# A change to a kernel

A Trainium2 kernel in raw Bass. Each change is traced through the code before it is run; then its result is given, and at the end why.

## The inputs

From the reference program:

~~~python
D_MODEL = 1024
BATCH = 1
SEQ = 512
DEPTH = 1
N_MEM = 256
Q_BLOCK = 128
RMS_EPS = 1e-6
NEG_INF = -1e30
ROPE_THETA = 10000.0
POS_OFFSET_MAX = 1024
DIFF_HEADS = 8
DIFF_HALF_DIM = 32
DIFF_V_DIM = 2 * DIFF_HALF_DIM
DIFF_QK_WIDTH = DIFF_HEADS * 2 * DIFF_HALF_DIM
DIFF_WIDTH = DIFF_HEADS * DIFF_V_DIM
MLA_HEADS = 8
MLA_Q_RANK = 256
MLA_KV_RANK = 128
MLA_NOPE_DIM = 64
MLA_ROPE_DIM = 32
MLA_QK_DIM = MLA_NOPE_DIM + MLA_ROPE_DIM
MLA_V_DIM = 64
MLA_WIDTH = MLA_HEADS * MLA_V_DIM
MIX_WIDTH = DIFF_WIDTH + MLA_WIDTH
IN_SPLITS = (DIFF_QK_WIDTH,
             2 * DIFF_QK_WIDTH,
             2 * DIFF_QK_WIDTH + DIFF_WIDTH,
             2 * DIFF_QK_WIDTH + DIFF_WIDTH + MLA_Q_RANK,
             2 * DIFF_QK_WIDTH + DIFF_WIDTH + MLA_Q_RANK + MLA_KV_RANK)
IN_PROJ_WIDTH = IN_SPLITS[-1] + MLA_ROPE_DIM
MEM_HEADS = 4
MEM_HEAD_DIM = 128
MEM_WIDTH = MEM_HEADS * MEM_HEAD_DIM
N_GROUPS = 4
EXPERTS_PER_GROUP = 8
N_EXPERTS = N_GROUPS * EXPERTS_PER_GROUP
def setup_inputs(seed=0):
    out = dict(first_inputs(seed))
    for name, value in second_inputs(seed + 1).items():
        if name != "x":
            out[name + "_2"] = value
    return out
def setup_inputs(seed=0):
    import zlib
    import numpy as np
    out = dict(_drawn_inputs(seed))
    spreads = {}
    factors = {'diff_lambda_q2': 3.245,
     'diff_lambda_k2': 7.009,
     'norm_cross_g': 8.0,
     'norm_mem_g': 5.101,
     'b_group_router': 5.846,
     'b_expert_router': 3.158,
     'ln_mix_2': 3.029,
     'ln_ffn_2': 2.937,
     'ln_mem_2': 8.0,
     'gdn_norm_2': 5.245,
     'swa_sinks_2': 35.524,
     'ln_kv_2': 8.0}
    for name, (base, spread) in spreads.items():
        noise = np.random.default_rng([zlib.crc32(name.encode()), seed]).standard_normal(out[name].shape)
        drawn = base * np.exp(spread * noise) if base else spread * noise
        out[name] = jnp.asarray(drawn.astype(out[name].dtype))
    for name, factor in factors.items():
        out[name] = (out[name] * factor).astype(out[name].dtype)
    return out
~~~

## The kernel

This version passes the check below. Parts that the changes do not touch are left out, as marked.

~~~python
import math
from collections import defaultdict
from contextlib import ExitStack
import concourse.bass as bass
import numpy as np
from concourse import mybir
F32 = mybir.dt.float32
F32R = mybir.dt.float32r
I32 = mybir.dt.int32
U32 = mybir.dt.uint32
ALU = mybir.AluOpType
ACT = mybir.ActivationFunctionType
AX_X = mybir.AxisListType.X
P = 128
S = 512
D = 1024
KT = D // P
QT = S // P
NMEM = 256
EPS = 1e-6
NEG = -1e30
DIFF_HEADS, DIFF_HALF, DIFF_V = 8, 32, 64
MLA_HEADS, MLA_NOPE, MLA_ROPE, MLA_V = 8, 64, 32, 64
MLA_QK = MLA_NOPE + MLA_ROPE
MEM_HEADS, MEM_DH1, MEM_DH2 = 4, 128, 64
# ... lines 26 to 33 stand in the diff
GDN_W = GDN_HEADS * GDN_D
CONV_K = 4
SWA_HEADS, SWA_KV, SWA_DH, SWA_ROT = 12, 2, 64, 16
D_FF = 2816
FF_TILES = D_FF // P
FF_PARTS = (8, 7, 7)
RING, SPLIT, BANKS = 6, 3, 2
CONST = {}
# ... lines 42 to 48 stand in the diff
C_INV_MLA, C_SIGN_MLA, C_INV_SWA, C_SIGN_SWA, C_TOKEN, C_EPS = range(6)
VEC = {}
_w = 0
for _n, _k in (("norm_mix", KT), ("norm_cross", KT), ("norm_mem", KT), ("norm_ffn", KT), ("ln_mem", KT),
               ("ln_mix0", KT), ("ln_mix1", KT), ("ln_ffn0", KT), ("ln_ffn1", KT), ("ln_kv", KT),
               ("ln_final", KT), ("mla_q", 2), ("mla_kv", 1), ("mla_out", 4), ("diff_out", 1),
               ("gdn_norm", 1), ("conv", 18 * CONV_K), ("sinks", SWA_HEADS), ("lam", 4 * DIFF_HALF),
# ... lines 56 to 69 left out
BASE = {}
# ... lines 71 to 76 left out
STAGE_OF = {_s[0]: _s for _s in STAGES}
TILE = [_s for _s in STAGES for _ in range(_s[1])]
class Events:
# ... lines 80 to 86 left out
    def done(self, ins, name, label=None, by=1):
        ins.then_inc(self.sem(name), by)
        self.count[name] = self.count.get(name, 0) + by
        if label is not None:
            self.seen[name, label] = self.count[name]
    def wait(self, eng, name, value):
        if self.waited.get((id(eng), name), 0) < value:
            eng.wait_ge(self.sem(name), value)
            self.waited[id(eng), name] = value
    def need(self, eng, name, label):
        self.wait(eng, name, self.plan[name, label])
    def step(self, eng, ins, name, label=None):
        self.done(ins, name, label)
        self.wait(eng, name, self.count[name])
MARKS = []
def program(nc, a, plan, stop=None):
    with ExitStack() as ctx:
        ev = Events(nc, ctx, plan)
        done, need, step = ev.done, ev.need, ev.step
        at = [16512]
        def place(name, shape, dt, where=None):
            size = int(np.prod(shape[1:])) * 4
            off = at[0] if where is None else where
            if where is None:
                at[0] += -(-size // 32) * 32
            return nc.alloc_sbuf_tensor_at(name, shape, dt, offset=off), off
        X, _ = place("x", [P, KT, S], F32)
        AR, ar_at = place("split_acts", [P, 32, S], F32R)
        AF, _ = place("split_acts_as_f32", [P, 32, S], F32, ar_at)
        WRAW, _ = place("w_raw", [P, RING, 1024], F32)
        WH, _ = place("w_high", [P, SPLIT, 1024], F32R)
        WL, _ = place("w_low", [P, SPLIT, 1024], F32R)
        H, _ = place("h", [P, 8, S], F32)
# ... lines 120 to 126 stand in the diff
        COLI, _ = place("columns_as_int", [P, 96], I32, col_at)
        COLU, _ = place("columns_as_uint", [P, 96], U32, col_at)
        ps = [ctx.enter_context(nc.psum_tensor(f"ps{i}", [P, 512], F32)) for i in range(8)]
        ps_lin, ps_s, ps_t, ps_o, ps_m = ps[0:2], ps[2:4], ps[4:6], ps[6], ps[7]
        def const(name, rows=P):
            o, w = CONST[name]
            return CB[0:rows, o:o + w]
        def col(i, rows=slice(0, P)):
            o = CONST["cols"][0] + i
            return CB[rows, o:o + 1]
        def vec(name, i=0, n=1, rows=slice(0, P)):
# ... lines 138 to 146 stand in the diff
        evacuated = [ctx.enter_context(nc.semaphore(f"evacuated{i}")) for i in range(BANKS)]
        def wait_evac(eng, t):
            eng.wait_ge(evacuated[t % BANKS], t // BANKS + 1)
        def wait_stage_evac(eng, name, upto=None):
            last = BASE[name] + (STAGE_OF[name][1] if upto is None else upto) - 1
            for t in (last - 1, last):
                if t >= BASE[name]:
                    wait_evac(eng, t)
        def wait_products(eng, name):
            eng.wait_ge(tile_done, BASE[name] + STAGE_OF[name][1])
        def segment_end(t):
            return MOE_AT if t < MOE_AT else N_TILES
        def split_high(act, t):
            _, _, kt, m, _ = TILE[t]
# ... lines 161 to 163 left out
            act.activation(WH[:, t % SPLIT, 0:kt * m], WRAW[:, t % RING, 0:kt * m],
                           ACT.Copy).then_inc(high_ready, 1)
        def split_low(dve, t):
            _, _, kt, m, _ = TILE[t]
            dve.wait_ge(high_ready, t + 1)
            dve.tensor_tensor(WL[:, t % SPLIT, 0:kt * m], WRAW[:, t % RING, 0:kt * m],
                              WH[:, t % SPLIT, 0:kt * m].bitcast(F32), ALU.subtract).then_inc(low_ready, 1)
        AHEAD = SPLIT - 1
        class Linear:
            def __init__(self, name, high, low, ready, take_act=None, take_dve=None, before=None):
                self.name, self.high, self.low, self.ready = name, high, low, ready
                self.take_act, self.take_dve, self.before = take_act, take_dve, before
                _, self.nt, self.kt, self.m, self.n = STAGE_OF[name]
                self.base = BASE[name]
            def tensor(self, pe):
                for j in range(self.nt):
# ... lines 180 to 184 left out
                    w = slice(0, self.kt * self.m)
                    wh = WH[:, t % SPLIT, w].rearrange("p (k m) -> p k m", m=self.m)
                    wl = WL[:, t % SPLIT, w].rearrange("p (k m) -> p k m", m=self.m)
                    for k in range(self.kt):
# ... lines 189 to 192 left out
                        last = pe.matmul(out, wl[:, k, :], self.high(k), start=False, stop=(k == self.kt - 1))
                    last.then_inc(tile_done, 1)
# ... lines 195 to 221 left out
        def taker(dest, waits=None):
            def take(act, j, t, out):
# ... lines 224 to 226 left out
                act.copy(dest(j), out).then_inc(evacuated[t % BANKS], 1)
            return take
        def add_to_x(dve, j, t, out):
            dve.wait_ge(tile_done, t + 1)
            dve.tensor_tensor(X[:, j, :], X[:, j, :], out, ALU.add).then_inc(evacuated[t % BANKS], 1)
# ... lines 232 to 236 left out
        class Norm:
            def __init__(self, name, kt, width, src, gain, dst, high, low, wait_src, wait_dst=None, scale=1.0 / D,
# ... lines 239 to 259 left out
            def scalar(self, act):
                w = self.width
                if not self.roots_of:
                    ev.wait(act, "ld_const", 16)
# ... lines 264 to 309 left out
            def tensor(self, pe):
                claim(pe)
                if not self.roots_of:
# ... lines 313 to 316 left out
                    for i in range(self.columns):
                        last = pe.matmul(ps_m[:, i:i + 1], self.total[:, i * P:(i + 1) * P], ones_col,
# ... lines 319 to 321 left out
                for i in range(self.columns):
                    last = pe.matmul(ps_m[:, i * P:(i + 1) * P], ROOTS[:, i:i + 1].to_broadcast([P, P]), ident,
# ... lines 324 to 360 left out
        class Transposes:
# ... lines 362 to 365 left out
            def tensor(self, pe):
                if self.wait_first:
                    self.wait_first(pe)
                for g, (blocks, _, waits) in enumerate(self.groups):
# ... lines 370 to 376 left out
                    last = None
                    for b, (src, at_) in enumerate(blocks):
                        rows = src.shape[0]
                        wid = src.shape[1]
                        last = pe.transpose(ps_t[n % 2][0:wid, at_:at_ + rows], src, ident[0:rows, 0:rows])
# ... lines 382 to 392 left out
        class Attention:
# ... lines 394 to 425 left out
            def pe_turn(self, pe, n):
# ... lines 427 to 433 left out
                for b in range(nb):
                    last = pe.transpose(ps_t[u % 2][:, b * P:(b + 1) * P], src[:, b * P:(b + 1) * P], ident)
                done(last, "turn_pe", u)
            def pe_values(self, pe, h):
# ... lines 438 to 444 left out
                rows, plan_ = self.pv(h)
                for lhs, (slot, src, q0, q1), first, lastk in plan_:
                    last = pe.matmul(ps_o[rows, q0:q1], lhs, self.turned[h % 2][:, slot, src:src + q1 - q0],
# ... lines 448 to 484 left out
            def act_out(self, act, h):
                g = self.h0 + h
                rows, _ = self.pv(h)
# ... lines 488 to 553 left out
        class HeadNorm:
# ... lines 555 to 560 left out
            def tensor(self, pe):
                n = self.parts
                claim(pe)
                for k in range(self.tiles):
                    need(pe, "hn_act", (self.name, "sq", k))
                    for i in range(QT):
                        c = (k * QT + i) * n
                        last = pe.matmul(ps_m[:, c:c + n], SC[:, k % 2, i * P:(i + 1) * P], self.members,
# ... lines 569 to 571 left out
                for k in range(self.tiles):
                    if k >= 2:
                        need(pe, "hn_dve", (self.name, k - 2))
                    for i in range(QT):
                        for r in range(n):
                            c, w = 4 + (k * QT + i) * n + r, P // n
                            last = pe.matmul(self.bank(k)[r * w:(r + 1) * w, i * P:(i + 1) * P],
# ... lines 579 to 603 left out
        def load_waits(eng, *names):
            for n in names:
                ev.wait(eng, "ld_" + n, 16)
        lam_v = VEC["lam"][0]
        def early_vector(dve):
            load_waits(dve, "const", "vec", "pos", "posc")
# ... lines 610 to 634 left out
        class Angles:
            def __init__(self, name, pos, inv, sign, cos, sin, wait):
                self.name, self.pos, self.inv, self.sign = name, pos, inv, sign
                self.cos, self.sin, self.wait = cos, sin, wait
            def tensor(self, pe):
                pass
            def vector(self, dve):
                st = lambda ins, label=None: step(dve, ins, "angle_dve", label)
                self.wait(dve)
# ... lines 644 to 660 left out
                st(dve.tensor_scalar(self.sin, self.sin, self.sign, None, ALU.mult), (self.name, "table"))
# ... lines 662 to 666 left out
        class Rope:
            def __init__(self, name, tiles, rows, perm, cos, sin, waits):
# ... lines 669 to 699 left out
        fl.append(Angles("mla", GI[:, 16, :], col(C_INV_MLA), col(C_SIGN_MLA), cos_m, sin_m,
                         lambda e: load_waits(e, "pos")))
        n_mix = Norm("mix", KT, S, x_tile, lambda k: vec("norm_mix", k), h_tile, hi, lo,
                     lambda e: load_waits(e, "x", "const", "vec"))
# ... lines 704 to 714 left out
        def causal_pv(v, heads_per_tile=2):
            def pv(h):
                rows = slice(64 * (h % 2), 64 * (h % 2) + 64)
# ... lines 718 to 730 left out
        n_cq = Norm("cq", 2, S, lambda k: g(12 + k), lambda k: vec("mla_q", k), lambda k: g(12 + k),
                    lambda k: AR[:, k, :], lambda k: AR[:, 2 + k, :], lambda e: wait_stage_evac(e, "in"),
# ... lines 733 to 755 left out
        def spread_kpe(act):
            need(act, "rope_dve", ("mla_q", MLA_HEADS))
            need(act, "turn_act", mla_v.t0 + MLA_HEADS - 1)
            for h in range(MLA_HEADS):
                done(act.copy(AF[64:96, 24 + h, :], G[64:96, 2, :]), "mla_act", "keys")
# ... lines 761 to 785 left out
        mh = AR[:, 16:20, :].rearrange("p k (a s) -> p (k a) s", a=2)
        ml = AR[:, 20:24, :].rearrange("p k (a s) -> p (k a) s", a=2)
        n_mem = Norm("mem", KT, NMEM, lambda k: raw1[:, k, :], lambda k: vec("norm_mem", k),
                     lambda k: raw1[:, k, :], lambda k: mh[:, k, :], lambda k: ml[:, k, :],
                     lambda e: (load_waits(e, "mem"), last_head(mla)(e)))
        n_mem.sq = n_mem.total = H[:, 0:4, :].rearrange("p k s -> p (k s)")
        n_mem.wait_src = lambda e: (load_waits(e, "mem"), need(e, *n_mo.ready(3)), need(e, *s_diff.ready(3)))
# ... lines 793 to 800 left out
        cross = Attention("cross", MEM_HEADS, "full", MEM_DH1 ** -0.5,
                          lambda h, i, r: (G[:, 4 + h, i * P:(i + 1) * P], mk[:, h, :]),
                          lambda i: NMEM, probs4, (AF[:, 16:18, :], AF[:, 18:20, :]),
                          lambda h: (slice(0, P), [(G[:, 12 + j, h * P:(h + 1) * P], (j, 0, 0, S), j == 0, j == 1)
# ... lines 805 to 814 left out
        GU32, _ = place("g_as_uint", [P, 24, S], U32, g_at)
        RW = G[:, 0, 0:KT * 36].rearrange("p (k c) -> p k c", c=36)
# ... lines 817 to 821 left out
        HOT = G[:, 2, 0:256].rearrange("p (t k e) -> p t k e", k=2, e=32)
        BOTH = G[:, 2, 256:384].rearrange("p (t e) -> p t e", e=32)
        BEG, NBF, END, NBI, POS, JUNK = (G[:, 3, 32 * k:32 * k + 32] for k in range(6))
        NBI = GI[:, 3, 96:128]
        DEST = G[:, 3, 256:264]
        DESTI, DBLK, DROW = (GI[:, 3, 264 + 8 * k:272 + 8 * k] for k in range(3))
        FBLK, FROW = G[:, 3, 288:296], G[:, 3, 296:304]
# ... lines 829 to 836 stand in the diff
            claim(pe)
            for i in range(QT):
                for k in range(KT):
                    need(pe, "norm_dve", ("ffn", "h", k))
                    last = pe.matmul(ps_m[:, i * 36:(i + 1) * 36], H[:, k, i * P:(i + 1) * P], RW[:, k, :],
                                     start=(k == 0), stop=(k == KT - 1))
            done(last, "route_pe", "logits")
            need(pe, "route_dve", "both")
            for i in range(QT):
                for j in range(i + 1):
                    pe.matmul(ps_m[:, 32 * i:32 * i + 32], const("upper") if j == i else const("ones"),
                              BOTH[:, j, :], start=(j == 0), stop=(j == i))
            for j in range(QT):
                last = pe.matmul(ps_m[:, 128:160], const("ones"), BOTH[:, j, :], start=(j == 0), stop=(j == QT - 1))
            done(last, "route_pe", "ranks")
# ... lines 852 to 858 left out
        def router_vector(dve):
            st = lambda ins, label=None: step(dve, ins, "route_dve", label)
            ts, tt = dve.tensor_scalar, dve.tensor_tensor
            load_waits(dve, "router")
            st(dve.memset(GL[:, :, :], -3e38))
            need(dve, "route_pe", "logits")
            for i in range(QT):
                st(tt(LG[:, i, :], ps_m[:, i * 36:(i + 1) * 36], vec("router_b", 0, 36), ALU.add))
            st(dve.tensor_copy(GL[:, :, 0:4], LG[:, :, 0:4]))
            for i in range(QT):
# ... lines 869 to 871 left out
                st(ts(TOP[:, i, 48:52], iota[:, 0:4], TOP[:, i, 36:37], None, ALU.is_equal))
                st(ts(SEL[:, i, :], LG[:, i, 4:12], TOP[:, i, 48:49], None, ALU.mult))
                for q in range(1, 4):
                    st(dve.scalar_tensor_tensor(out=SEL[:, i, :], in0=LG[:, i, 4 + 8 * q:12 + 8 * q],
                                                scalar=TOP[:, i, 48 + q:49 + q], in1=SEL[:, i, :],
                                                op0=ALU.mult, op1=ALU.add))
                st(dve.max(TOP[:, i, 16:24], SEL[:, i, :]))
                st(dve.max_index(TOPU[:, i, 24:32], TOP[:, i, 16:24], SEL[:, i, :]))
                st(ts(TOP[:, i, 32:33], TOP[:, i, 0:1], -1.0, None, ALU.mult))
                st(ts(TOP[:, i, 33:34], TOP[:, i, 16:17], -1.0, None, ALU.mult), ("neg", i))
                st(dve.tensor_copy(TOP[:, i, 38:40], TOPU[:, i, 24:26]))
                st(ts(TOP[:, i, 37:38], TOP[:, i, 36:37], float(PER_GROUP), None, ALU.mult))
                st(ts(TOP[:, i, 38:40], TOP[:, i, 38:40], TOP[:, i, 37:38], None, ALU.add))
                for q in range(2):
                    st(ts(HOT[:, i, q, :], iota[:, 0:32], TOP[:, i, 38 + q:39 + q], None, ALU.is_equal))
                st(tt(BOTH[:, i, :], HOT[:, i, 0, :], HOT[:, i, 1, :], ALU.add), "both")
            for i in range(QT):
                need(dve, "route_act", ("exp", i))
                st(dve.reciprocal(TOP[:, i, 44:45], TOP[:, i, 34:35]))
                st(ts(TOP[:, i, 45:46], TOP[:, i, 35:36], 1.0, None, ALU.add))
                st(dve.reciprocal(TOP[:, i, 46:47], TOP[:, i, 45:46]))
                st(tt(WTS[:, i, 0:1], TOP[:, i, 44:45], TOP[:, i, 46:47], ALU.mult))
# ... lines 894 to 900 stand in the diff
            st(ts(BEG, BEG, float(SLOTS), None, ALU.mult))
            for i in range(QT):
                st(tt(POS, BEG, ps_m[:, 32 * i:32 * i + 32], ALU.add), "ranks_read")
                for q in range(2):
# ... lines 905 to 913 stand in the diff
            st(dve.scalar_tensor_tensor(out=FROW, in0=FROW, scalar=float(NBC), in1=FBLK, op0=ALU.mult, op1=ALU.add))
# ... lines 915 to 921 stand in the diff
            st(dve.tensor_reduce(G[0:1, 19, 64:64 + NBC], table, AX_X, ALU.add))
            st(ts(BLK_E, G[0:1, 19, 64:64 + NBC], float(N_EXPERTS - 1), None, ALU.min))
            st(dve.tensor_copy(N_BLK, END[0:1, 31:32]), "plan")
        fl.append(On(tensor=router_tensor, scalar=router_scalar, vector=router_vector))
        rows_out = Transposes("rows", [
            ([(H[:, 4 * half + c, i * P:(i + 1) * P], c * P) for c in range(4)],
             (g(4 + 2 * i + half), lambda b: b[:, :]), None) for i in range(QT) for half in range(2)],
            wait_first=lambda e: need(e, "norm_dve", ("ffn", "h", KT - 1)))
        fl.append(rows_out)
        msem = lambda n: ctx.enter_context(nc.semaphore(n))
        m_load = [msem(f"m_load{p}") for p in range(6)]
        m_high, m_low, m_done = msem("m_high"), msem("m_low"), msem("m_done")
# ... lines 934 to 946 stand in the diff
        WLM = AR[:, 20:32, :].rearrange("p (q k) s -> p q (k s)", k=2)
# ... lines 948 to 954 stand in the diff
                sp.wait_ge(m_low, 6 * b + p + 1)
                sp.dma_start(WRAW[:, p, :], a["w_experts"][bass.ds(e, 1), p, :, :].rearrange("a p n -> (a p) n")
# ... lines 957 to 976 stand in the diff
            act.wait_ge(m_done, 6 * b + p + 1)
            act.activation(whm(p), WRAW[:, p, :], ACT.Copy).then_inc(m_high, 1)
        def moe_low(dve, b, p):
# ... lines 980 to 1000 stand in the diff
            need(pe, "turn_act", rows_out.t0 + 2 * QT - 1)
# ... lines 1002 to 1035 stand in the diff
            with act.Fori(0, cnt) as b:
                act.activation(ROOTS[:, 63:64], col(C_EPS), ACT.Silu)
                for p in range(EARLY, PIECES):
                    moe_high(act, b, p)
# ... lines 1040 to 1054 stand in the diff
        def moe_vector(dve):
            cnt = n_blocks(dve)
            dve.sem_inc(m_low, 6)
            for p in range(EARLY):
                moe_low(dve, 0, p)
            x_split_low(dve, 0)
            with dve.Fori(0, cnt) as b:
                for p in range(EARLY, PIECES):
                    moe_low(dve, b, p)
# ... lines 1064 to 1090 stand in the diff
            ev.wait(pool, "st_rows", 16 * QT)
            cnt = n_blocks(pool)
# ... lines 1093 to 1121 stand in the diff
        def combine_vector(dve):
            for i in range(QT):
                ev.wait(dve, f"ld_y{i}", 32)
                step(dve, dve.tensor_scalar(YG(i, 0), YG(i, 0), WTS[:, i, 0:1], None, ALU.mult), "comb_dve")
                step(dve, dve.scalar_tensor_tensor(out=YG(i, 0), in0=YG(i, 1), scalar=WTS[:, i, 1:2],
                                                   in1=YG(i, 0), op0=ALU.mult, op1=ALU.add),
                     "comb_dve", ("sum", i))
                for q in range(2):
                    need(dve, "comb_pe", (i, q))
                    xs = X[:, 4 * q:4 * q + 4, i * P:(i + 1) * P]
                    done(dve.tensor_tensor(xs, xs, ps_s[q][:, :].rearrange("p (c t) -> p c t", t=P), ALU.add),
                         "comb_dve", ("x", i, q))
        def combine_tensor(pe):
            for i in range(QT):
                need(pe, "comb_dve", ("sum", i))
                for q in range(2):
                    if i:
                        need(pe, "comb_dve", ("x", i - 1, q))
                    for c in range(4):
                        k = 4 * q + c
                        last = pe.transpose(ps_s[q][:, c * P:(c + 1) * P], YG(i, 0)[:, k * P:(k + 1) * P], ident)
                    done(last, "comb_pe", (i, q))
# ... lines 1144 to 1154 left out
        mh2 = AR[:, 24:28, :].rearrange("p k (a s) -> p (k a) s", a=2)
        ml2 = AR[:, 28:32, :].rearrange("p k (a s) -> p (k a) s", a=2)
        n_mem2 = Norm("mem2", KT, NMEM, lambda k: raw1[:, k, :], lambda k: vec("ln_mem", k),
                      lambda k: raw1[:, k, :], lambda k: mh2[:, k, :], lambda k: ml2[:, k, :],
                      lambda e: (load_waits(e, "mem2"), moe_through(e)), wait_dst=x_final1)
# ... lines 1160 to 1176 left out
        def gdn_act(act, j, t, out):
            act.wait_ge(tile_done, t + 1)
            if j < N_CONV:
# ... lines 1180 to 1183 left out
                act.copy(cbuf(j)[:, PAD:PAD + S], out).then_inc(evacuated[t % BANKS], 1)
            elif j < N_CONV + GDN_HEADS:
                act.activation(AF[:, 16 + j - N_CONV, :], out, ACT.Silu).then_inc(evacuated[t % BANKS], 1)
            else:
                act.copy(AF[:, 22 + j - N_CONV - GDN_HEADS, :], out).then_inc(evacuated[t % BANKS], 1)
# ... lines 1189 to 1219 left out
        def gates_vector(dve):
            st = lambda ins, label=None: step(dve, ins, "gate_dve", label)
            r = slice(0, GDN_HEADS)
            ts = dve.tensor_scalar
# ... lines 1224 to 1302 left out
            st(dve.tensor_tensor(BG, BG, COL[:, 48:72], ALU.mult), "cols")
# ... lines 1304 to 1319 left out
        LT, TT, RR, UU, INT = (heads_of(W4, q * GDN_W) for q in range(5))
# ... lines 1321 to 1332 left out
        def six(pe, banks, lhs, rhs, name, label, waits=lambda q: None, more=None):
            for q, (h0, h1) in enumerate(halves):
                waits(q)
                for h in range(h0, h1):
                    out = pair(banks, q)[:, h - h0, :]
                    last = pe.matmul(out, lhs(h), rhs(h), start=True, stop=more is None)
                    if more:
                        last = pe.matmul(out, more[0](h), more[1](h), start=False, stop=True)
                done(last, name, (label, q))
        def gdn_tensor(pe):
            N = "gdn_pe"
            for c in range(QT):
# ... lines 1345 to 1356 left out
                for q, (h0, h1) in enumerate(halves):
                    for h in range(h0, h1):
                        last = pe.transpose(pair(bank_b, q)[:, h - h0, :], TT[:, h, :], ident)
                    done(last, N, ((c, "Lt"), q))
                need(pe, "gdn_dve", (c, "intra", 1))
                for q, (h0, h1) in enumerate(halves):
                    need(pe, "gdn_act", (c, "Lt", q))
                    for h in range(h0, h1):
                        last = pe.transpose(pair(bank_b, q)[:, h - h0, :], UU[:, h, :], ident)
# ... lines 1366 to 1495 left out
        def swiglu(l, n, following):
            fl.append(n)
            for p, width in enumerate(FF_PARTS):
                name = f"gu{l}{p}"
                ready = {}
                def take_act(act, j, t, out, name=name, width=width, p=p):
                    i, up = j // 2, j % 2
                    if not up:
# ... lines 1504 to 1506 left out
                        act.activation(H[:, i % 2, :], out, ACT.Silu).then_inc(evacuated[t % BANKS], 1)
# ... lines 1508 to 1533 left out
        fl.append(Angles("swa", GI[:, 16, :], col(C_INV_SWA), col(C_SIGN_SWA), cos_s, sin_s,
                         lambda e: load_waits(e, "pos2")))
# ... lines 1536 to 1540 left out
        fl.append(Rope("swa_k", [g(0), g(1)], P, const("perm_swa"), cos_s, sin_s,
# ... lines 1542 to 1547 left out
        fl.append(Rope("swa_q", [g(5 + k) for k in range(6)], P, const("perm_swa"), cos_s, sin_s,
                       lambda e: wait_stage_evac(e, "swaq")))
        per_kv = SWA_HEADS // SWA_KV
        def swa_scores(h, i, r):
            rows = out_rows(h)
            return G[rows, 5 + h // 2, i * P:(i + 1) * P], G[rows, h // per_kv, max(i - 1, 0) * P:(i + 1) * P]
# ... lines 1554 to 1579 left out
        def load_tile(sp, t):
            name, _, kt, m, _ = TILE[t]
            if t >= RING:
                sp.wait_ge(low_ready, t - RING + 1)
            sp.dma_start(WRAW[:, t % RING, 0:kt * m], a["w_" + name][t - BASE[name]]).then_inc(w_loaded[t % RING], 16)
# ... lines 1585 to 1589 left out
        def _(sp):
            done(sp.dma_start(CB[:, :], a["consts"]), "ld_const", by=16)
            done(sp.dma_start(VB[:, :], a["vectors"]), "ld_vec", by=16)
            done(sp.dma_start(X[:, :, :], a["x_t"]), "ld_x", by=16)
            for t in range(MOE_AT):
                load_tile(sp, t)
            for i in range(QT):
                need(sp, "turn_act", rows_out.t0 + 2 * i + 1)
                done(sp.dma_start(rows_h[i * P:(i + 1) * P, :],
                                  G[:, 4 + 2 * i:6 + 2 * i, :].rearrange("p k s -> p (k s)")), "st_rows", by=16)
            moe_sync(sp)
            for t in range(MOE_AT, min(last_tile + 2, N_TILES)):
                load_tile(sp, t)
            cuts[stop or "final"][1](sp)
            done(sp.dma_start(a["out"], X[:, :, :]), "st_out", by=16)
            ev.wait(sp, "st_out", 16)
        @block.gpsimd
# ... lines 1607 to 1612 stand in the diff
            need(pool, *n_mem.ready(KT - 1))
            done(pool.dma_start(raw1, a["mem2_t"]), "ld_mem2", by=16)
            moe_gpsimd(pool)
            if not stop or stop not in ("moe", "first"):
                gdn_gpsimd(pool)
                need(pool, "gdn_dve", (QT - 1, "S"))
                done(pool.dma_start(GI[:, 16, :], a["pos2"].partition_broadcast(P)), "ld_pos2", by=16)
        @block.tensor
        def _(pe):
            load_waits(pe, "const")
# ... lines 1623 to 1627 left out
        def _(act):
# ... lines 1629 to 1631 left out
        def _(dve):
            for stage in fl:
                stage.vector(dve)
    return ev.seen
def _feature_major(x):
    return np.ascontiguousarray(x.T.reshape(-1, P, x.shape[0]).transpose(1, 0, 2))
def _tiles(w, cols):
    k = w.shape[0] // P
    return np.ascontiguousarray(
        np.stack([w[:, c].reshape(k, P, len(c)).transpose(1, 0, 2).reshape(P, k * len(c)) for c in cols]))
def _blocks(n, width=P, at=0):
    return [np.arange(at + i * width, at + (i + 1) * width) for i in range(n)]
def _constants():
    p, f = np.arange(P)[:, None], np.arange(P)[None, :]
    c = {"ident": p == f, "upper": p < f, "lower": p > f, "incl": p >= f, "ones": p + f >= 0,
         "causal": np.where(f <= p, 0.0, NEG), "prev": np.where(f > p, 0.0, NEG),
         "blk64": p // 64 == f // 64}
    rope = np.where(f >= 64, 64 + (f - 64 + 16) % 32, -1)
    c["perm_mla"] = (p == rope) & (f >= 64) & (f < 96)
    d = f % 64
    c["perm_swa"] = (p == f - d + (d + SWA_ROT // 2) % SWA_ROT) & (d < SWA_ROT)
# ... lines 1653 to 1659 stand in the diff
    cols[:, C_INV_MLA] = np.where((q >= 64) & (q < 96), 10000.0 ** (-(2.0 * (r % 16)) / 32), 0)
    cols[:, C_SIGN_MLA] = np.where(r < 16, -1, 1)
    e = q % 64
    cols[:, C_INV_SWA] = np.where(e < 16, 500000.0 ** (-(2.0 * (e % 8)) / 16), 0)
    cols[:, C_SIGN_SWA] = np.where(e < 8, -1, 1)
    cols[:, C_TOKEN] = q
    cols[:, C_EPS] = EPS
    c["cols"] = cols
    return np.ascontiguousarray(np.concatenate([np.asarray(c[n], np.float32) for n in CONST], axis=1))
def _vectors(i):
    col = lambda v: v.reshape(-1, P).T
    row = lambda v: np.broadcast_to(v.reshape(1, -1), (P, v.size))
    few = lambda v: np.concatenate([v.reshape(-1, 1), np.zeros((P - v.size, 1), v.dtype)])
    v = {"norm_mix": col(i["norm_mix_g"]), "norm_cross": col(i["norm_cross_g"]), "norm_mem": col(i["norm_mem_g"]),
         "norm_ffn": col(i["norm_ffn_g"]), "ln_mem": col(i["ln_mem_2"]), "ln_kv": col(i["ln_kv_2"]),
         "ln_final": col(i["ln_final_2"]), "mla_q": col(i["mla_q_norm_g"]), "mla_kv": col(i["mla_kv_norm_g"]),
         "mla_out": col(i["mla_out_g"]), "diff_out": np.concatenate([i["diff_out_g"].reshape(-1, 1)] * 2),
         "gdn_norm": col(i["gdn_norm_2"]), "sinks": row(i["swa_sinks_2"]),
         "conv": i["gdn_conv_2"][0].reshape(CONV_K, 18, P).transpose(2, 1, 0).reshape(P, -1),
         "lam": row(np.concatenate([i[f"diff_lambda_{n}"].reshape(-1) for n in ("q1", "k1", "q2", "k2")])),
         "a_log": few(i["gdn_A_log_2"]), "dt": few(i["gdn_dt_bias_2"]),
         "router_b": row(np.concatenate([i["b_group_router"].reshape(-1), i["b_expert_router"].reshape(-1)])),
# ... lines 1682 to 1684 left out
    return np.ascontiguousarray(np.concatenate([v[n] for n in VEC], axis=1))
def _arrays(i):
    w_in, w_gdn = i["w_in"][0], i["gdn_w_in_2"][0]
    a = {"x_t": _feature_major(i["x"][0]), "mem_t": _feature_major(i["mem"][0]),
         "mem2_t": _feature_major(i["mem_2"][0]), "consts": _constants(), "vectors": _vectors(i),
         "pos": i["positions"].reshape(S), "pos2": i["positions_2"].reshape(S),
         "pos_col": np.ascontiguousarray(i["positions"].reshape(QT, P).T)}
    a["router_w"] = np.ascontiguousarray(
        np.concatenate([i["w_group_router"][0], i["w_expert_router"][0]], axis=1)
        .reshape(KT, P, 36).transpose(1, 0, 2))
    a["w_in"] = _tiles(w_in, _blocks(15))
    a["w_kpe"] = _tiles(w_in, [np.arange(15 * P, 15 * P + MLA_ROPE)])
# ... lines 1697 to 1702 left out
    gu = np.concatenate([i["w_expert_gate"][0], i["w_expert_up"][0]], axis=2)
    gu = gu.reshape(N_EXPERTS, 4, 2, P, 512).transpose(0, 1, 3, 2, 4).reshape(N_EXPERTS, 4, P, 1024)
    a["w_experts"] = np.ascontiguousarray(
        np.concatenate([gu, i["w_expert_down"][0].reshape(N_EXPERTS, 2, P, 1024)], axis=1))
    a["w_mem2"] = np.concatenate([_tiles(i["w_mem_kv_2"][l], _blocks(4)) for l in range(2)])
# ... lines 1708 to 1712 left out
    a["w_kv"] = _tiles(i["w_kv_2"], [np.tile(kv[0], 2), np.tile(kv[1], 2), np.concatenate(kv[2:])])
# ... lines 1714 to 1723 left out
def _described(nc, shapes):
    aps = {n: nc.dram_tensor(n, list(shape), mybir.dt.from_np(dtype), kind="ExternalInput").ap()
           for n, (shape, dtype) in shapes.items()}
    aps["out"] = nc.dram_tensor("out", [P, KT, S], F32, kind="ExternalOutput").ap()
# ... lines 1728 to 1740 left out
~~~

## The check

Each version is built for the chip and then run in the instruction-level simulator with its race detector on. The run must end, and the outputs must be finite and agree with the reference within bounds. A version can fail by a data race, a semaphore race, a deadlock, NaN or inf, wrong values, a read of memory that it has not written, or a refusal by the build. The simulator fills memory that was never written with NaN and refuses most reads of bytes that still belong to an earlier tile. The race detector takes semaphore waits and drains, with what follows from them, as order. Queue order serves between TensorE's matmuls and transposes, except in the row-tile case below; on another engine it does not order a compute instruction's write after an earlier compute instruction's read, whatever the distance. It also counts as data races, when nothing orders them, two engines on one PSUM bank and 32-partition quadrant, reads included; two matmuls from different row tiles of one tiling mode into one bank and quadrant; and two Pool instructions in which different Q7 cores both read or both write the same 16 partitions, the cores being counted from each operand's start partition. A wait on an engine's compute instruction covers its earlier compute instructions. Most reads of SBUF or PSUM bytes last written under another tensor's name are refused, padding included.

## Change 1, to the kernel above

~~~diff
--- before.py
+++ after.py
@@ -26,8 +26,10 @@
 N_GROUPS, PER_GROUP = 4, 8
 N_EXPERTS = N_GROUPS * PER_GROUP
 EXPERT_FF = 256
-SLOTS = 128
+SLOTS = 64
 NB_MAX = -(-(2 * S + N_EXPERTS * (SLOTS - 1)) // SLOTS)
+NB_MIN = 2 * S // SLOTS
+SLOT_BITS = SLOTS.bit_length() - 1
 NBC = NB_MAX + 1
 LAMBDA_INIT = 0.8 - 0.6 * math.exp(0.0)
 GDN_HEADS, GDN_D = 6, 128
@@ -42,7 +44,7 @@
 _w = 0
 for _n, _k in (("ident", P), ("upper", P), ("lower", P), ("incl", P), ("causal", P), ("prev", P),
                ("ones", P), ("blk64", P), ("perm_mla", P), ("perm_swa", P), ("first_level", P),
-               ("levels", 7 * P), ("iota", 48), ("cols", 8)):
+               ("levels", 7 * P), ("iota", 56), ("cols", 8)):
     CONST[_n] = (_w, _k)
     _w += _k
 CONST_W = _w
@@ -120,7 +122,8 @@
         SC, sc_at = place("scratch", [P, 2, S], F32)
         G, g_at = place("g", [P, 24, S], F32)
         GI, _ = place("g_as_int", [P, 24, S], I32, g_at)
-        CB, _ = place("consts", [P, CONST_W], F32)
+        CB, cb_at = place("consts", [P, CONST_W], F32)
+        CBI, _ = place("consts_as_int", [P, CONST_W], I32, cb_at)
         VB, _ = place("vectors", [P, VEC_W], F32)
         ROOTS, _ = place("roots", [P, 64], F32)
         COL, col_at = place("columns", [P, 96], F32)
@@ -138,9 +141,9 @@
             o = VEC[name][0] + i
             return VB[rows, o:o + n]
         ident = const("ident")
-        slot_tok = nc.dram_tensor("slot_tok", [P * NBC, 1], I32).ap()
+        slot_tok = nc.dram_tensor("slot_tok", [SLOTS * NBC, 1], I32).ap()
         rows_h = nc.dram_tensor("rows_h", [S, D], F32).ap()
-        rows_y = nc.dram_tensor("rows_y", [(NB_MAX + 2) * SLOTS, D], F32).ap()
+        rows_y = nc.dram_tensor("rows_y", [(NB_MAX + 1) * SLOTS, D], F32).ap()
         w_loaded = [ctx.enter_context(nc.semaphore(f"w_loaded{i}")) for i in range(RING)]
         high_ready, low_ready, tile_done = (ctx.enter_context(nc.semaphore(n))
                                             for n in ("high_ready", "low_ready", "tile_done"))
@@ -829,8 +832,8 @@
         IDX, YIDX = GU32[:, 3, 304:312], GU32[:, 17, 128:136]
         TOKI = GI[:, 3, 320:324]
         WTS = G[:, 17, 160:168].rearrange("p (t k) -> p t k", k=2)
-        IDS, ID_COL = GI[:, 17, 0:NBC], GI[:, 18, 0:1]
-        BLK_E, N_BLK = GI[0:1, 19, 0:NBC], GI[0:1, 19, 48:49]
+        IDS, ID_COL = GI[0:SLOTS, 17, 0:NBC], GI[0:SLOTS, 18, 0:1]
+        BLK_E, N_BLK = GI[0:1, 19, 0:NBC], GI[0:1, 19, 60:61]
         iota = const("iota")
         def router_tensor(pe):
             ev.wait(pe, "ld_router", 16)
@@ -894,7 +897,7 @@
                 st(tt(WTS[:, i, 1:2], WTS[:, i, 0:1], TOP[:, i, 35:36], ALU.mult))
             need(dve, "route_pe", "ranks")
             st(ts(NBI, ps_m[:, 128:160], float(SLOTS - 1), None, ALU.add))
-            st(ts(NBI, NBI, 7, None, ALU.arith_shift_right))
+            st(ts(NBI, NBI, SLOT_BITS, None, ALU.arith_shift_right))
             st(dve.tensor_copy(NBF, NBI))
             st(dve.tensor_tensor_scan(END, const("ones")[:, 0:32], NBF, 0.0, ALU.mult, ALU.add))
             st(tt(BEG, END, NBF, ALU.subtract))
@@ -905,9 +908,9 @@
                     st(dve.tensor_tensor_reduce(out=JUNK, in0=HOT[:, i, q, :], in1=POS, scale=1.0, scalar=0.0,
                                                 op0=ALU.mult, op1=ALU.add,
                                                 accum_out=DEST[:, 2 * i + q:2 * i + q + 1]))
-            st(dve.tensor_copy(YIDX, DEST))
+            st(ts(YIDX, DEST, float(SLOTS), None, ALU.add))
             st(dve.tensor_copy(DESTI, DEST))
-            st(ts(DBLK, DESTI, 7, None, ALU.arith_shift_right))
+            st(ts(DBLK, DESTI, SLOT_BITS, None, ALU.arith_shift_right))
             st(ts(DROW, DESTI, SLOTS - 1, None, ALU.bitwise_and))
             st(dve.tensor_copy(FBLK, DBLK))
             st(dve.tensor_copy(FROW, DROW))
@@ -915,7 +918,7 @@
             st(dve.tensor_copy(IDX, FROW))
             for i in range(QT):
                 st(ts(TOKI[:, i:i + 1], col(C_TOKEN), float(i * P), None, ALU.add), "slots")
-            table = AF[0:1, 16:19, :].rearrange("p k s -> p (k s)")[:, 0:NBC * 32].rearrange(
+            table = AF[0:1, 16:20, :].rearrange("p k s -> p (k s)")[:, 0:NBC * 32].rearrange(
                 "p (b e) -> p b e", e=32)
             st(tt(table, END[0:1, :].unsqueeze(1).to_broadcast([1, NBC, 32]),
                   iota[0:1, 0:NBC].unsqueeze(2).to_broadcast([1, NBC, 32]), ALU.is_le))
@@ -934,13 +937,13 @@
         x_ids, x_rows, x_turned, x_high, x_low = (msem(n) for n in ("x_ids", "x_rows", "x_turned", "x_high", "x_low"))
         m_silu, m_hidden, h_turned, h_high, h_low = (msem(n) for n in ("m_silu", "m_hidden", "h_turned", "h_high",
                                                                        "h_low"))
-        y_taken, y_stored, y_all, y_over, x_go, w_over = (msem(n) for n in ("y_taken", "y_stored", "y_all", "y_over", "x_go", "w_over"))
-        XB = G[:, 12:14, :].rearrange("p k s -> p (k s)")
-        YB = G[:, 14:16, :]
-        SG, HID = G[:, 16, 0:256], G[:, 16, 256:512]
-        XH = AR[:, 0:2, :].rearrange("p k s -> p (k s)")
-        XL = AR[:, 2:4, :].rearrange("p k s -> p (k s)")
-        HH, HL = AR[:, 4, 0:256], AR[:, 5, 0:256]
+        y_taken, y_stored, y_over, x_go, w_over = (msem(n) for n in ("y_taken", "y_stored", "y_over", "x_go", "w_over"))
+        rows = slice(0, SLOTS)
+        XB = G[rows, 12:14, :].rearrange("p k s -> p (k s)")
+        YB = G[rows, 14:16, :]
+        SG, HID = G[rows, 16, 0:256], G[rows, 16, 256:512]
+        XH, XL = AR[:, 0, :], AR[:, 1, :]
+        HH, HL = AR[:, 4, 0:2 * SLOTS], AR[:, 5, 0:2 * SLOTS]
         ps_gu, ps_y = ps_s[0], (ps_o, ps_s[1])
         PIECES, EARLY = 6, 4
         WHM = AR[:, 8:20, :].rearrange("p (q k) s -> p q (k s)", k=2)
@@ -948,7 +951,7 @@
         whm, wlm = (lambda p: WHM[:, p, :]), (lambda p: WLM[:, p, :])
         def n_blocks(eng):
             need(eng, "route_dve", "plan")
-            return eng.value_load(N_BLK, min_val=2 * S // SLOTS, max_val=NB_MAX)
+            return eng.value_load(N_BLK, min_val=NB_MIN, max_val=NB_MAX)
         def moe_sync(sp):
             cnt = n_blocks(sp)
             def load(b, e, p):
@@ -957,20 +960,23 @@
                              ).then_inc(m_load[p], 16)
             expert = lambda b: sp.value_load(BLK_E[:, bass.ds(b, 1)], min_val=0, max_val=N_EXPERTS - 1)
             e0 = sp.value_load(BLK_E[:, 0:1], min_val=0, max_val=N_EXPERTS - 1)
+            ev.wait(sp, "st_fill", 16)
             sp.wait_ge(low_ready, MOE_AT)
             for p in range(EARLY):
                 load(0, e0, p)
-            with sp.Fori(cnt, NB_MAX + 1) as b:
-                sp.dma_start(rows_y[bass.ds(b * SLOTS, SLOTS), :],
-                               G[:, 4:6, :].rearrange("p k s -> p (k s)")).then_inc(y_all, 16)
             with sp.Fori(0, cnt) as b:
-                sp.sem_inc(y_all, 16)
                 e = expert(b)
                 for p in range(EARLY, PIECES):
                     load(b, e, p)
                 e = expert(b + 1)
                 for p in range(EARLY):
                     load(b + 1, e, p)
+                sp.wait_ge(y_taken, 2 * b + 2)
+                sp.dma_start(rows_y[bass.ds(b * SLOTS, SLOTS), :],
+                             YB.rearrange("p k s -> p (k s)")).then_inc(y_stored, 16)
+            sp.wait_ge(y_taken, 2 * cnt + 2)
+            sp.dma_start(rows_y[bass.ds(cnt * SLOTS, SLOTS), :],
+                         YB.rearrange("p k s -> p (k s)")).then_inc(y_stored, 16)
             sp.wait_ge(m_low, 6 * cnt + 10)
         def moe_high(act, b, p):
             act.wait_ge(m_load[p], 16 * b + 16)
@@ -980,21 +986,17 @@
             dve.wait_ge(m_high, 6 * b + p + 1)
             dve.tensor_tensor(wlm(p), WRAW[:, p, :], whm(p).bitcast(F32), ALU.subtract).then_inc(m_low, 1)
         def x_split_high(act, b):
-            for q in range(2):
-                act.wait_ge(x_turned, 2 * b + q + 1)
-                act.activation(XH[:, q * 512:(q + 1) * 512], ps_t[q][:, :], ACT.Copy).then_inc(x_high, 1)
+            act.wait_ge(x_turned, b + 1)
+            act.activation(XH, ps_t[0][:, :], ACT.Copy).then_inc(x_high, 1)
         def x_split_low(dve, b):
-            for q in range(2):
-                dve.wait_ge(x_high, 2 * b + q + 1)
-                dve.tensor_tensor(XL[:, q * 512:(q + 1) * 512], ps_t[q][:, :],
-                                  XH[:, q * 512:(q + 1) * 512].bitcast(F32), ALU.subtract).then_inc(x_low, 1)
+            dve.wait_ge(x_high, b + 1)
+            dve.tensor_tensor(XL, ps_t[0][:, :], XH.bitcast(F32), ALU.subtract).then_inc(x_low, 1)
         def x_turn(pe, b):
             pe.wait_ge(x_rows, 16 * b + 16)
-            for q in range(2):
-                for c in range(4):
-                    k = 4 * q + c
-                    last = pe.transpose(ps_t[q][:, c * P:(c + 1) * P], XB[:, k * P:(k + 1) * P], ident)
-                last.then_inc(x_turned, 1)
+            for k in range(KT):
+                last = pe.transpose(ps_t[0][:, k * SLOTS:(k + 1) * SLOTS], XB[:, k * P:(k + 1) * P],
+                                    ident[rows, rows])
+            last.then_inc(x_turned, 1)
         def moe_tensor(pe):
             cnt = n_blocks(pe)
             pe.wait_ge(tile_done, MOE_AT)
@@ -1002,34 +1004,36 @@
             pe.sem_inc(m_done, PIECES)
             x_turn(pe, 0)
             with pe.Fori(0, cnt) as b:
-                pe.wait_ge(x_low, 2 * b + 2)
+                pe.wait_ge(x_low, b + 1)
                 for p in range(4):
                     pe.wait_ge(m_low, 6 * b + p + 7)
                     for kk in range(2):
                         k = 2 * p + kk
-                        xs, w = slice(k * P, (k + 1) * P), slice(kk * 512, kk * 512 + 512)
-                        pe.matmul(ps_gu[:, :], XH[:, xs], whm(p)[:, w], start=(k == 0), stop=False)
-                        pe.matmul(ps_gu[:, :], XH[:, xs], wlm(p)[:, w], start=False, stop=False)
-                        last = pe.matmul(ps_gu[:, :], XL[:, xs], whm(p)[:, w], start=False, stop=(k == 7))
+                        xs, w = slice(k * SLOTS, (k + 1) * SLOTS), slice(kk * 512, kk * 512 + 512)
+                        pe.matmul(ps_gu[rows, :], XH[:, xs], whm(p)[:, w], start=(k == 0), stop=False)
+                        pe.matmul(ps_gu[rows, :], XH[:, xs], wlm(p)[:, w], start=False, stop=False)
+                        last = pe.matmul(ps_gu[rows, :], XL[:, xs], whm(p)[:, w], start=False, stop=(k == 7))
                     last.then_inc(m_done, 1)
                 x_turn(pe, b + 1)
                 pe.wait_ge(m_hidden, b + 1)
                 for q in range(2):
-                    last = pe.transpose(ps_m[:, q * P:(q + 1) * P], HID[:, q * P:(q + 1) * P], ident)
+                    last = pe.transpose(ps_m[:, q * SLOTS:(q + 1) * SLOTS], HID[:, q * P:(q + 1) * P],
+                                        ident[rows, rows])
                 last.then_inc(h_turned, 1)
                 pe.wait_ge(h_low, b + 1)
                 for k in range(2):
                     pe.wait_ge(m_low, 6 * b + k + 11)
-                    hs = slice(k * P, (k + 1) * P)
+                    hs = slice(k * SLOTS, (k + 1) * SLOTS)
                     for n in range(2):
                         w = slice(n * 512, n * 512 + 512)
-                        pe.matmul(ps_y[n][:, :], HH[:, hs], whm(4 + k)[:, w], start=(k == 0), stop=False)
-                        pe.matmul(ps_y[n][:, :], HH[:, hs], wlm(4 + k)[:, w], start=False, stop=False)
-                        last = pe.matmul(ps_y[n][:, :], HL[:, hs], whm(4 + k)[:, w], start=False, stop=(k == 1))
+                        pe.matmul(ps_y[n][rows, :], HH[:, hs], whm(4 + k)[:, w], start=(k == 0), stop=False)
+                        pe.matmul(ps_y[n][rows, :], HH[:, hs], wlm(4 + k)[:, w], start=False, stop=False)
+                        last = pe.matmul(ps_y[n][rows, :], HL[:, hs], whm(4 + k)[:, w], start=False, stop=(k == 1))
                     last.then_inc(m_done, 1)
         def moe_scalar(act):
             cnt = n_blocks(act)
             act.wait_ge(tile_done, MOE_AT)
+            act.sem_inc(y_taken, 2)
             for p in range(EARLY):
                 moe_high(act, 0, p)
             x_split_high(act, 0)
@@ -1040,15 +1044,15 @@
                 for p in range(2):
                     moe_high(act, b + 1, p)
                 act.wait_ge(m_done, 6 * b + 10)
-                act.activation(SG, ps_gu[:, 0:256], ACT.Silu).then_inc(m_silu, 1)
+                act.activation(SG, ps_gu[rows, 0:256], ACT.Silu).then_inc(m_silu, 1)
                 x_split_high(act, b + 1)
                 act.wait_ge(h_turned, b + 1)
-                act.activation(HH, ps_m[:, 0:256], ACT.Copy).then_inc(h_high, 1)
+                act.activation(HH, ps_m[:, 0:2 * SLOTS], ACT.Copy).then_inc(h_high, 1)
                 for p in range(2, EARLY):
                     moe_high(act, b + 1, p)
                 act.wait_ge(m_done, 6 * b + 12)
                 act.wait_ge(y_stored, 16 * b + 16)
-                act.copy(YB[:, 0, :], ps_y[0][:, :]).then_inc(y_taken, 1)
+                act.copy(YB[:, 0, :], ps_y[0][rows, :]).then_inc(y_taken, 1)
             act.wait_ge(m_done, 6 * cnt + 6)
             act.wait_ge(m_low, 6 * cnt + 10)
             act.sem_inc(w_over, 1)
@@ -1064,27 +1068,25 @@
                 for p in range(2):
                     moe_low(dve, b + 1, p)
                 dve.wait_ge(m_silu, b + 1)
-                dve.tensor_tensor(HID, SG, ps_gu[:, 256:512], ALU.mult).then_inc(m_hidden, 1)
+                dve.tensor_tensor(HID, SG, ps_gu[rows, 256:512], ALU.mult).then_inc(m_hidden, 1)
                 x_split_low(dve, b + 1)
                 dve.wait_ge(h_high, b + 1)
-                dve.tensor_tensor(HL, ps_m[:, 0:256], HH.bitcast(F32), ALU.subtract).then_inc(h_low, 1)
+                dve.tensor_tensor(HL, ps_m[:, 0:2 * SLOTS], HH.bitcast(F32), ALU.subtract).then_inc(h_low, 1)
                 for p in range(2, EARLY):
                     moe_low(dve, b + 1, p)
                 dve.wait_ge(m_done, 6 * b + 12)
                 dve.wait_ge(y_stored, 16 * b + 16)
-                dve.tensor_copy(YB[:, 1, :], ps_y[1][:, :]).then_inc(y_taken, 1)
+                dve.tensor_copy(YB[:, 1, :], ps_y[1][rows, :]).then_inc(y_taken, 1)
         def gather_rows(pool, ids):
             pool.indirect_dma_start(out=XB, out_offset=None, in_=rows_h,
                                     in_offset=bass.IndirectOffsetOnAxis(ap=ids, axis=0)).then_inc(x_rows, 16)
         def moe_gpsimd(pool):
             need(pool, "route_dve", "slots")
-            step(pool, pool.memset(IDS, 0), "slots_pool")
-            done(pool.dma_start(slot_tok.rearrange("(p b) a -> p (b a)", b=NBC), IDS), "st_zero", by=16)
             ev.wait(pool, "st_zero", 16)
             for c in range(2 * QT):
                 done(pool.indirect_dma_start(out=slot_tok, out_offset=bass.IndirectOffsetOnAxis(
                     ap=IDX[:, c:c + 1], axis=0), in_=TOKI[:, c // 2:c // 2 + 1], in_offset=None,
-                    bounds_check=P * NBC - 1), "st_slots", by=16)
+                    bounds_check=SLOTS * NBC - 1), "st_slots", by=16)
             ev.wait(pool, "st_slots", 2 * QT * 16)
             done(pool.dma_start(IDS, slot_tok.rearrange("(p b) a -> p (b a)", b=NBC)), "ld_slots", by=16)
             ev.wait(pool, "ld_slots", 16)
@@ -1093,29 +1095,23 @@
             pool.tensor_copy(ID_COL, IDS[:, 0:1]).then_inc(x_ids, 1)
             pool.wait_ge(x_ids, 1)
             gather_rows(pool, ID_COL)
-            pool.dma_start(rows_y[(NB_MAX + 1) * SLOTS:(NB_MAX + 2) * SLOTS, :],
-                           G[:, 4:6, :].rearrange("p k s -> p (k s)")).then_inc(y_stored, 16)
             with pool.Fori(0, cnt) as b:
                 pool.wait_ge(x_rows, 16 * b + 16)
                 pool.tensor_copy(ID_COL, IDS[:, bass.ds(b + 1, 1)]).then_inc(x_ids, 1)
                 pool.wait_ge(x_ids, b + 2)
-                pool.wait_ge(x_turned, 2 * b + 2)
+                pool.wait_ge(x_turned, b + 1)
                 pool.sem_inc(x_go, 1)
                 gather_rows(pool, ID_COL)
-                pool.wait_ge(y_taken, 2 * b + 2)
-                pool.dma_start(rows_y[bass.ds(b * SLOTS, SLOTS), :],
-                               YB.rearrange("p k s -> p (k s)")).then_inc(y_stored, 16)
             pool.wait_ge(y_stored, 16 * cnt + 16)
             pool.sem_inc(y_over, 1)
-            pool.wait_ge(y_all, 16 * (NB_MAX + 1))
             for i in range(QT):
                 for q in range(2):
                     if i >= 2:
                         need(pool, "comb_dve", ("sum", i - 2))
                         need(pool, "comb_pe", (i - 2, 1))
                     done(pool.indirect_dma_start(
-                        out=YG(i, q), out_offset=None, in_=rows_y[0:NB_MAX * SLOTS, :], in_offset=bass.IndirectOffsetOnAxis(
-                            ap=YIDX[:, 2 * i + q:2 * i + q + 1], axis=0), bounds_check=NB_MAX * SLOTS - 1),
+                        out=YG(i, q), out_offset=None, in_=rows_y, in_offset=bass.IndirectOffsetOnAxis(
+                            ap=YIDX[:, 2 * i + q:2 * i + q + 1], axis=0), bounds_check=(NB_MAX + 1) * SLOTS - 1),
                         f"ld_y{i}", by=16)
         YG = lambda i, q: G[:, 4 * (i % 2) + 2 * q:4 * (i % 2) + 2 * q + 2, :].rearrange("p k s -> p (k s)")
         fl.append(On(tensor=moe_tensor, scalar=moe_scalar, vector=moe_vector, gpsimd=moe_gpsimd))
@@ -1607,6 +1603,12 @@
         def _(pool):
             done(pool.dma_start(GI[:, 16, :], a["pos"].partition_broadcast(P)), "ld_pos", by=16)
             done(pool.dma_start(COLI[:, 40:44], a["pos_col"]), "ld_posc", by=16)
+            load_waits(pool, "const")
+            zeros = CBI[0:SLOTS, CONST["perm_mla"][0]:CONST["perm_mla"][0] + NBC]
+            done(pool.dma_start(slot_tok.rearrange("(p b) a -> p (b a)", b=NBC), zeros), "st_zero", by=16)
+            done(pool.dma_start(rows_y[(NB_MIN + 1) * SLOTS:, :].rearrange("(n p) d -> p n d", p=P),
+                                CB[:, 0:D].unsqueeze(1).to_broadcast([P, (NB_MAX - NB_MIN) * SLOTS // P, D])),
+                 "st_fill", by=16)
             need(pool, "rope_dve", ("mla_q", MLA_HEADS))
             done(pool.dma_start(raw1, a["mem_t"]), "ld_mem", by=16)
             done(pool.dma_start(RW, a["router_w"]), "ld_router", by=16)
@@ -1653,7 +1655,7 @@
     pair = lambda i, j, s: (i // (2 * s) == j // (2 * s)) & ((i // s) % 2 == 1) & ((j // s) % 2 == 0)
     c["first_level"] = pair(p, f, 1)
     c["levels"] = np.concatenate([pair(f, p, 1 << k) for k in range(7)], axis=1)
-    c["iota"] = np.broadcast_to(np.arange(48), (P, 48))
+    c["iota"] = np.broadcast_to(np.arange(56), (P, 56))
     q = np.arange(P)
     cols = np.zeros((P, 8), np.float64)
     r = (q - 64) % 32
~~~

### Trace

1. Hunks in order.
 - Constants: `SLOTS` 128 to 64; `NB_MIN`, `SLOT_BITS` new.
 - `iota` grows from 48 to 56 columns.
 - `CBI` is placed at `cb_at` as a second tensor, "consts_as_int".
 - `slot_tok` becomes `SLOTS * NBC` rows; `rows_y` becomes `(NB_MAX + 1) * SLOTS`.
 - `IDS` and `ID_COL` take 64 partitions; `N_BLK` moves to column 60.
 - Shifts use `SLOT_BITS`; `YIDX` adds 64; `table` spans AF 16:20.
 - `y_all` is dropped; `XB`, `YB`, `SG`, `HID` take 64 rows; `XH`, `XL` take one tile each.
 - `moe_sync` waits `st_fill`, stores `YB` in its loop and once after it.
 - x splits and `x_turn` use only `ps_t[0]`, one increment per block.
 - PE writes `ps_gu[rows]`, `ps_y[n][rows]`, `ps_m[:, 0:128]`; ACT adds 2 to `y_taken`.
 - Pool loses its memset, zeroing and stores; early Pool code gains a zero DMA from `CBI` and a `rows_y` fill from `CB`.

2. Numbers: 1024 + 32·63 = 3040, and 3040/64 rounds up to `NB_MAX` = 48, so `NBC` = 49, `NB_MIN` = 16 and `SLOT_BITS` = 6. `iota` has 56 columns, at least 49. `table` needs 49·32 = 1568 elements; four tiles give 2048. `BLK_E` ends at column 49, `N_BLK` is column 60, and the scratch sums are 64:113, so none overlap. In tile 17, `IDS` ends at 49 and `YIDX` starts at 128.

3. SBUF space. From 16512: X 16384, AR 65536, WRAW 24576, WH and WL 24576, H 16384, SC 4096 and G 49152 end at 217216. CB is 18·128 + 56 + 8 = 2368 columns, 9472 bytes, ending at 226688. The visible vectors are 347 columns, 1408 bytes when padded; ROOTS is 256 and COL is 384, giving 228736 against 229376. Growth is 32 bytes; `CBI` adds none. Some vector entries are in left-out lines, so the total is not fully closed, but 640 bytes stay free of what is visible.

4. Slot addressing. `IDX` is row·49 + block, with row = dest & 63 and block = dest >> 6. `slot_tok.rearrange("(p b) a -> p (b a)", b=NBC)` gives 64 partitions of 49, matching `IDS`. The largest index is 64·49 − 1, the bounds check value. Agreement holds.

5. Who writes the bytes of the new early read? The source of the zero DMA is `zeros = CBI[0:SLOTS, CONST["perm_mla"][0]:... + NBC]`. The only printed load of that range is `done(sp.dma_start(CB[:, :], a["consts"]), "ld_const", by=16)`, through tensor "consts". No printed line writes "consts_as_int". The values would be right: `perm_mla` requires `f >= 64`, so columns 0 to 48 are zero, and float zero has integer zero bits. The order is right too, through `load_waits(pool, "const")`. The name is not: the bytes were last written as "consts" and are read as "consts_as_int". The check refuses most reads of bytes last written under another tensor's name.

6. Does the older code show that such alias reads are tolerated? `NBI` is written and copied through `GI`; `TOPU` by `max_index` and read as `TOPU`; `DESTI`, `DBLK`, `DROW` stay in `GI` and are converted by `tensor_copy` into `FBLK`, `FROW`; `IDX` stays in `GU32`. `WH` is read as float by `.bitcast(F32)` on its own tensor, never through an alias. The removed zeroing read `IDS` after `pool.memset(IDS, 0)`, one name. The printed sites thus offer no counterexample, and the new read breaks the pattern. The refusal stands.

7. `rows_y` fill: rows from 17·64 = 1088 to 3136 are 2048, which is 16·128, and the broadcast is [128, 16, 1024] from `CB[:, 0:D]` under its own name. The eight first constants are finite, −1e30 included. `ev.wait(sp, "st_fill", 16)` puts the stores after the fill.

8. Store pipeline. ACT does `sem_inc(y_taken, 2)`. SP trip 0 waits 2, stores stale `YB` to block 0, and `y_stored` reaches 16; ACT and DVE then wait 16 and write `YB`, so `y_taken` is 4. Trip 1 waits 4 and stores block 0's result at rows 64 to 127. At trip 15 SP waits 32; with cnt = 16 the last wait is 34, writing rows 1024 to 1087. `YIDX` = DEST + 64 matches. Pool waits `16 * cnt + 16` = 272, all 17 stores. With cnt = 16, blocks 0 to 16 are stored and 17 to 48 filled, so every row of `rows_y` is written. The Trainium skill states that only a DMA's full count means all its data landed; two stores cannot be in flight together, since the next needs `y_taken`, which follows the previous full 16.

9. Is stale `YB`, G tiles 14 and 15 on rows 0:64, written before trip 0? Tile 15's writers are in left-out lines, so this stays open; nothing rests on it.

10. Could SP's store block the loads? In trip b the loads for b+1 require `m_low` up to 6b+10, which is DVE's low splits of block b's early pieces, made before or in trip b−1. The store needs copies of b−1 only. ACT's copy of b needs this store, and no load ahead of it depends on that copy. No cycle forms.

11. x path. `x_turn(pe, b + 1)` overwrites `ps_t[0]` after `pe.wait_ge(x_low, b + 1)`, which covers both readers. `XH` is rewritten after `x_turned` b+2, and that transpose follows block b's matmuls; the Trainium skill has matmuls complete in program order. DVE reads the bank only after ACT's `x_high`. The XB transposes take [64,128] to [128,64] with a 64 by 64 identity; eight of them fill 512 columns.

12. `m_hidden` and `h_low` still gate PE against the readers of `ps_gu` and `ps_m`. `w_loaded` and `m_load` counts are unchanged. With `y_all` gone, Pool's `y_stored` wait through SP also covers the fill.

13. Weighing: the schedule, addresses and counts of the slot change trace cleanly. The `CBI` read is certain on every schedule and comes near the start of Pool's stream, before any MoE work. The forecast is a refusal at that zero DMA because its bytes were last written as "consts".

Verdict before the run: it reads memory that it has not written, or goes out of bounds (chance of passing: 13 in 100).

### Result

The version read memory that it had not written, or went out of bounds.

~~~text
RuntimeError: Attempt to read data for sbuf tensor consts_as_int_60 (id: 17) accessed memory that's potentially conflicting with
  - consts_59 (line 114, 
~~~

## Trying a fix

Step 5 of the trace found this fault. The message, cut after "line 114,", names `consts_as_int_60` as the tensor read and `consts_59` as the conflicting one: `CBI` reads at `zeros` what `ld_const` wrote as `CB`. A repair can supply the same zero bits as int32 under the written name.

~~~diff
--- before.py
+++ after.py
@@ -123,6 +123,5 @@
         G, g_at = place("g", [P, 24, S], F32)
         GI, _ = place("g_as_int", [P, 24, S], I32, g_at)
-        CB, cb_at = place("consts", [P, CONST_W], F32)
-        CBI, _ = place("consts_as_int", [P, CONST_W], I32, cb_at)
+        CB, _ = place("consts", [P, CONST_W], F32)
         VB, _ = place("vectors", [P, VEC_W], F32)
         ROOTS, _ = place("roots", [P, 64], F32)
@@ -1605,5 +1604,5 @@
             done(pool.dma_start(COLI[:, 40:44], a["pos_col"]), "ld_posc", by=16)
             load_waits(pool, "const")
-            zeros = CBI[0:SLOTS, CONST["perm_mla"][0]:CONST["perm_mla"][0] + NBC]
+            zeros = CB[0:SLOTS, CONST["perm_mla"][0]:CONST["perm_mla"][0] + NBC].bitcast(I32)
             done(pool.dma_start(slot_tok.rearrange("(p b) a -> p (b a)", b=NBC), zeros), "st_zero", by=16)
             done(pool.dma_start(rows_y[(NB_MIN + 1) * SLOTS:, :].rearrange("(n p) d -> p n d", p=P),
~~~

The zero DMA now reads tensor "consts" after `ld_const`, and `bitcast(I32)` keeps the 49 zero words and both sides int32, as `WH` is already viewed as float. No count or SBUF byte changes. The main risk is a hidden second fault: the trip 0 store reads stale `YB`, and the last writer and name of tile 15 stand in left-out lines. The traced counts otherwise hold, so a pass is more likely. Chance of passing: 79 in 100.

The patched version read memory that it had not written, or went out of bounds.

~~~text
RuntimeError: Attempt to read data for sbuf tensor g_57 (id: 14) accessed memory that's partially uninitialized
~~~

### A second try, on top of the first

The first fault is gone: `consts_as_int` is no longer named, and a fault that it hid shows. The message says that a read through "g", `g_57`, met bytes partly never written; it names no tile or line. The likely read is SP's trip 0 store, the point step 9 left open. `act.sem_inc(y_taken, 2)` satisfies SP's wait for 2·0 + 2 with no copy behind it. SP then reads `YB`, tiles 14 and 15 on rows 0:64, while ACT and DVE first write it only after `y_stored` reaches 16. Tile 15 likely has no full earlier writer. The removed priming stores read tiles 4 and 5, filled by `rows_out`. A repair can write both halves of `YB` before the two counts arrive. ACT can attach one count to each of two copies from the constants, so the offset of one block stays.

~~~diff
--- before.py
+++ after.py
@@ -1033,5 +1033,6 @@
             cnt = n_blocks(act)
             act.wait_ge(tile_done, MOE_AT)
-            act.sem_inc(y_taken, 2)
+            for q in range(2):
+                act.copy(YB[:, q, :], CB[rows, q * 512:(q + 1) * 512]).then_inc(y_taken, 1)
             for p in range(EARLY):
                 moe_high(act, 0, p)
~~~

Both halves of `YB` are finite before SP's wait for 2 passes; block 0 is never gathered, since `YIDX` adds 64. Counts stay 2 before the loop and 2 per block. DVE's later write follows `y_stored`, hence the store and both copies. ACT's waits on "plan" and `tile_done` should order the copies after earlier users of tiles 14 and 15. What remains is a left-out user, or an unwritten read elsewhere in "g"; a pass is likely. Chance of passing: 84 in 100.

The patched version passed the check.

The pass confirms that writing both halves of `YB` before SP's first wait removes the unwritten read; the patched version was not run on a chip. It cures the fault and keeps the whole change, at the price of two more ACT copies. The missing writer of tile 15 was a guess at left-out lines, and no run tested either copy alone, so the one on tile 14 is not proven necessary.

## Why change 1 failed

Two rules of the check decide the case. The first is "Most reads of SBUF or PSUM bytes last written under another tensor's name are refused". The kernel before the change placed no second tensor over `CB`, and it zeroed `slot_tok` from `IDS`, which Pool had itself filled with `pool.memset(IDS, 0)`.

The second fault falls under the rule against a read of memory that the version has not written. Before the change, Pool stored `YB` only after `pool.wait_ge(y_taken, 2 * b + 2)`, whose counts came from the copies of that same block. The change lets a bare `sem_inc` stand for the first two counts.

By the code a chip would not be harmed by either read. `perm_mla` is nonzero only for `f >= 64`, so its first 49 columns are zero, and float zero has the same bits as integer zero. The stale block lands in rows 0 to 63 of `rows_y`, which `YIDX`, at least 64, never names. The first patch moves the same bytes under another name, and the second gives defined values to a block that nothing gathers, so neither should change a result on a chip.

The trace in hindsight. The forecast was right. Step 5 decided it, naming the `CB` load, the missing writer of "consts_as_int" and the closed `ld_const` order; step 6 checked the printed alias tensors for a counterexample and found none. The sums recount: 3040/64 gives 48 blocks, the visible space ends at 228736, the fill is 2048 rows, and the last waits are 34 and 272. Step 3 rested partly on left-out vector entries.

Step 8 had the counts right and saw that trip 0 stores stale `YB`. Step 9 asked the right question and left it open, but its "nothing rests on it" is false: the values of block 0 are not used, yet the check refuses the read itself. The first try's run stopped on an unwritten read in "g", and the patched version, which writes `YB` first, passed. Step 13's statement that the counts trace cleanly covers the numbers, not what the first two of `y_taken` stand for.

To carry over. When a change adds a second tensor at an existing SBUF offset to read data as another dtype, check under which name those bytes were last written. Correct order and correct bits do not save the read in this check, while a `.bitcast` of the owning tensor passed. When a bare semaphore increment primes a pipeline, ask also what the first trip reads and who has written it, even if its result is never used.
